# A change to a kernel

A Trainium2 kernel in Tile. Each change is traced through the code before it is run; then its result is given, and at the end why.

## The inputs

From the reference program:

~~~python
D_MODEL = 1024
BATCH = 1
SEQ = 1024
DEPTH = 1
GRID_W = 64
CTX_LEN = 256
N_HEADS_NA = 8
HEAD_DIM_NA = 64
WIN_H = 8
WIN_W = 16
NA_QCOLS = 16
NA_KCOLS = 32
N_HEADS_MLA = 8
MLA_Q_RANK = 768
MLA_KV_RANK = 256
MLA_NOPE_DIM = 64
MLA_ROPE_DIM = 32
MLA_V_DIM = 64
D_FF = 2816
ROPE_BASE = 10000.0
RMS_EPS = 1e-6
ATTN_QBLOCK = 128
N_MOD = 9
HALF_STEP = 0.5
NA_WIDTH = N_HEADS_NA * HEAD_DIM_NA
MLA_QK_DIM = MLA_NOPE_DIM + MLA_ROPE_DIM
IN_SPLITS = (NA_WIDTH, 2 * NA_WIDTH, 3 * NA_WIDTH, 3 * NA_WIDTH + MLA_Q_RANK,
             3 * NA_WIDTH + MLA_Q_RANK + MLA_KV_RANK,
             3 * NA_WIDTH + MLA_Q_RANK + MLA_KV_RANK + MLA_ROPE_DIM)
IN_COLS = IN_SPLITS[-1] + 2 * D_MODEL
kernel_name = 'hybrid_natten_mla_macaron_block'
_drawn_inputs = setup_inputs
def setup_inputs(seed: int = 0) -> dict:
    key = jax.random.key(seed)
    ks = jax.random.split(key, 24)
    nrm = lambda k, shape, s: jax.random.normal(k, shape, jnp.float32) * s
    D = D_MODEL
    return {
        'x': nrm(ks[0], (BATCH, SEQ, D), 1.0),
        'c': nrm(ks[1], (BATCH, D), 1.0),
        'ctx': nrm(ks[2], (BATCH, CTX_LEN, D), 1.0),
        'c_ctx': nrm(ks[3], (D,), 1.0),
        'w_ada': nrm(ks[4], (DEPTH, D, N_MOD * D), 0.5 * D ** -0.5),
        'b_ada': nrm(ks[5], (DEPTH, N_MOD * D), 0.02),
        'norm_g': 1.0 + nrm(ks[6], (DEPTH, 6, D), 0.02),
        'ffn1_w1': nrm(ks[7], (DEPTH, D, D_FF), D ** -0.5),
        'ffn1_w3': nrm(ks[8], (DEPTH, D, D_FF), D ** -0.5),
        'ffn1_w2': nrm(ks[9], (DEPTH, D_FF, D), D_FF ** -0.5),
        'w_in': nrm(ks[10], (DEPTH, D, IN_COLS), D ** -0.5),
        'b_gate': nrm(ks[11], (DEPTH, 2 * D), 0.1),
        'g_q_lora': 1.0 + nrm(ks[12], (DEPTH, MLA_Q_RANK), 0.02),
        'g_kv_lora': 1.0 + nrm(ks[13], (DEPTH, MLA_KV_RANK), 0.02),
        'w_uq': nrm(ks[14], (DEPTH, MLA_Q_RANK, N_HEADS_MLA * MLA_QK_DIM), MLA_Q_RANK ** -0.5),
        'w_ukv': nrm(ks[15], (DEPTH, MLA_KV_RANK, N_HEADS_MLA * (MLA_NOPE_DIM + MLA_V_DIM)), MLA_KV_RANK ** -0.5),
        'rpb': nrm(ks[16], (DEPTH, N_HEADS_NA, 2 * WIN_H - 1, 2 * WIN_W - 1), 0.1),
        'w_o_na': nrm(ks[17], (DEPTH, NA_WIDTH, D), NA_WIDTH ** -0.5),
        'w_o_mla': nrm(ks[18], (DEPTH, N_HEADS_MLA * MLA_V_DIM, D), (N_HEADS_MLA * MLA_V_DIM) ** -0.5),
        'w_out': nrm(ks[19], (DEPTH, D, D), D ** -0.5),
        'ffn2_w1': nrm(ks[20], (DEPTH, D, D_FF), D ** -0.5),
        'ffn2_w3': nrm(ks[21], (DEPTH, D, D_FF), D ** -0.5),
        'ffn2_w2': nrm(ks[22], (DEPTH, D_FF, D), D_FF ** -0.5),
    }
def setup_inputs(seed=0):
    import zlib
    import numpy as np
    out = dict(_drawn_inputs(seed))
    spreads = {}
    factors = {'norm_g': 5.431, 'b_gate': 5.141, 'g_q_lora': 8.0, 'g_kv_lora': 8.0, 'rpb': 8.0}
    for name, (base, spread) in spreads.items():
        noise = np.random.default_rng([zlib.crc32(name.encode()), seed]).standard_normal(out[name].shape)
        drawn = base * np.exp(spread * noise) if base else spread * noise
        out[name] = jnp.asarray(drawn.astype(out[name].dtype))
    for name, factor in factors.items():
        out[name] = (out[name] * factor).astype(out[name].dtype)
    return out
~~~

## The kernel

This version passes the check below.

~~~python
from contextlib import ExitStack
from itertools import chain
import concourse.bass as bass
import concourse.tile as tile
from concourse import mybir
from concourse._compat import with_exitstack
F32 = mybir.dt.float32
F32R = mybir.dt.float32r
BF16 = mybir.dt.bfloat16
AF = mybir.ActivationFunctionType
ALU = mybir.AluOpType
AX = mybir.AxisListType
P = 128
D = 1024
DFF = 2816
NF = DFF // P
NLAT = 1024
NCTX = 256
KD = D // P
NH = 8
QR = 768
QK = 96
EPS = 1e-6
MS = QK ** -0.5
GN = 14
NEG = -3.0e38
FMIN = -3.4028235e38
KSTART = (0, 8, 24, 32)
BVAR = (0, 1, 1, 2)
CHUNKS = ((0, 512), (512, 512), (1024, 256))
def f32(ap):
    return ap.bitcast(F32)
@with_exitstack
def hybrid_block(ctx: ExitStack, tc: tile.TileContext, a: dict, out: bass.AP):
    nc = tc.nc
    PSUM = bass.MemoryType.PSUM
    DRAM = bass.MemoryType.DRAM
    cp = ctx.enter_context(tc.tile_pool(name="consts", bufs=1))
    up = ctx.enter_context(tc.tile_pool(name="units", bufs=32))
    wp = ctx.enter_context(tc.tile_pool(name="weights", bufs=12))
    rp = ctx.enter_context(tc.tile_pool(name="raw", bufs=2))
    t2p = ctx.enter_context(tc.tile_pool(name="half", bufs=8))
    sp = ctx.enter_context(tc.tile_pool(name="stats", bufs=12))
    ps = ctx.enter_context(tc.tile_pool(name="ps", bufs=1, space=PSUM))
    dp = ctx.enter_context(tc.tile_pool(name="scratch", bufs=1, space=DRAM))
    count = [0]
    def nm(s):
        count[0] += 1
        return f"{s}_{count[0]}"
    def U(dt=F32):
        return up.tile([P, 1024], dt, tag="u", name=nm("u"))
    def W(dt=F32R):
        return wp.tile([P, 1024], dt, tag="w", name=nm("w"))
    def RAW():
        return rp.tile([P, 1024], F32, tag="r", name=nm("r"))
    def T2(dt=F32, n=512):
        return t2p.tile([P, n], dt, tag="t", name=nm("t"))
    def ST(n=1):
        return sp.tile([P, n], F32, tag=f"st{n}", name=nm("st"))
    def DR(shape):
        n = nm("d")
        return dp.tile(shape, F32, tag=n, name=n)
    PBUFS = {"s": 3, "m": 3, "v": 2}
    def PB(tag):
        return ps.tile([P, 512], F32, tag=tag, name=nm(tag), bufs=PBUFS[tag])
    turn = [0]
    def PA():
        turn[0] += 1
        return PB(("m", "s")[turn[0] % 2])
    last_load = [None]
    def ld(dst, src):
        i = nc.sync.dma_start(dst, src)
        if last_load[0] is not None:
            tc.add_manual_dep(
                i.ins,
                last_load[0],
                mybir.DependencyInfo(mybir.DependencyClass.NoSync, mybir.DependencyReason.DATA),
                reason="loads in order",
            )
        last_load[0] = i.ins.name
        return i
    def store(dst, src):
        return nc.sync.dma_start(dst, src)
    def const(name, shape, src=None, dt=F32):
        t = cp.tile(shape, dt, tag=name, name=name)
        if src is not None:
            ld(t, src)
        return t
    pinned = [False]
    def pin(i):
        if pinned[0]:
            tc.keep_in_program_order(i)
        return i
    def mmul(o, s, m, start, stop):
        return pin(nc.tensor.matmul(o, s, m, start=start, stop=stop))
    def turn_(o, x, i):
        return pin(nc.tensor.transpose(o, x, i))
    def mm3(o, s, m, start, stop):
        mmul(o, s[0], m[0], start=start, stop=False)
        mmul(o, s[0], m[1], start=False, stop=False)
        mmul(o, s[1], m[0], start=False, stop=stop)
    def split(src, pool_tile=None, n=1024):
        hi = (pool_tile or W)(F32R)
        lo = (pool_tile or W)(F32R)
        nc.scalar.copy(hi[:, :n], src)
        nc.vector.tensor_tensor(lo[:, :n], src, f32(hi[:, :n]), op=ALU.subtract)
        return hi, lo
    def load_split(src, n=1024, pool_tile=None, raw=None):
        r = (raw or RAW)()
        ld(r[:, :n], src)
        return split(r[:, :n], pool_tile, n)
    cT = const("cT", [P, KD, 2])
    ident = const("ident", [P, P])
    bada = const("bada", [P, 9, KD])
    ng = const("ng", [P, 6, KD])
    gqkv = const("gqkv", [P, 8])
    bg = const("bg", [P, 16])
    head = [U() for _ in range(4)]
    for t, x in enumerate(head):
        ld(x, a["x"][t * P:(t + 1) * P, :])
        if t == 1:
            ld(cT, a["cT"])
            ld(ident, a["ident"])
    mhalf = const("mhalf", [P, 2])
    nc.gpsimd.memset(mhalf, -0.5)
    sc = const("sc", [P, KD, 32])
    nc.gpsimd.memset(sc, 0.0)
    nc.scalar.activation(sc[:, :, 0:2], cT, AF.Silu)
    mod = [const(f"mod{m}", [P, 2, KD]) for m in range(9)]
    class Ada:
        def __init__(self, m):
            self.m = m
            self.bank = PB("v")
        def step(self, k, raw):
            r = raw()
            ld(r, a["wada"][k * P:(k + 1) * P, self.m * D:(self.m + 1) * D])
            for g in range(4):
                mmul(self.bank[32 * g:32 * g + 32, :256], sc[:, k, :], r[:, g * 256:(g + 1) * 256],
                                 start=(k == 0), stop=(k == KD - 1))
        def end(self):
            rows = T2()
            nc.vector.tensor_copy(rows[:, :256], self.bank[:, :256])
            pt = PB("v").rearrange("p (t g c) -> p t g c", t=4, c=32)
            for t in range(2):
                turn_(pt[:, t, :, :], rows[:, t * P:(t + 1) * P], ident)
            b = bada[:, self.m, :].rearrange("p (g t) -> p g t", t=2)
            for v in range(2):
                nc.vector.tensor_tensor(mod[self.m][:, v, :].rearrange("p (g t) -> p g t", t=2),
                                        pt[:, 0:2, :, v].rearrange("p t g -> p g t"), b, op=ALU.add)
    def scale_col(name, m, g, nv):
        t = const(name, [P, 2, KD])
        for v in range(nv):
            nc.vector.scalar_tensor_tensor(t[:, v, :], mod[m][:, v, :], 1.0, ng[:, g, :], op0=ALU.add, op1=ALU.mult)
        return t
    def gate_rows(m, g, v, weight):
        col = ST(8)
        nc.vector.scalar_tensor_tensor(col, mod[m][:, v, :], float(weight), ng[:, g, :], op0=ALU.mult, op1=ALU.mult)
        row = U()
        for h in range(2):
            pb = PB("s")
            for k in range(4):
                turn_(pb[:, k * P:(k + 1) * P], col[:, 4 * h + k:4 * h + k + 1].to_broadcast([P, P]), ident)
            nc.scalar.copy(row[:, h * 512:(h + 1) * 512], pb)
        return row
    def rstd(src, n):
        junk = T2(BF16, 1024)
        ss = ST()
        nc.scalar.activation(junk[:, :n], src, AF.Square, accum_out=ss)
        r = ST()
        nc.gpsimd.tensor_scalar(ss, ss, 1.0 / n, EPS, op0=ALU.mult, op1=ALU.add)
        nc.gpsimd.tensor_tensor(r, ss, mhalf[:, 0:1], op=ALU.pow)
        return r
    class Hid:
        def __init__(self, chunks):
            self.t = {}
            for ci in chunks:
                n = CHUNKS[ci][1]
                kk = 1024 // n
                for hl in range(2):
                    us = [U(F32R) for _ in range(KD // kk)]
                    for k in range(KD):
                        self.t[ci, k, hl] = us[k // kk][:, (k % kk) * n:(k % kk + 1) * n]
        def get(self, ci, k, lo=0, n=None):
            n = CHUNKS[ci][1] if n is None else n
            return [self.t[ci, k, hl][:, lo:lo + n] for hl in range(2)]
    flip = [0]
    def modulate(h, ci, xs, acol, scol, v, bank=None):
        for _ in modulated(h, ci, xs, acol, scol, v, bank or PA):
            pass
    def modulated(h, ci, xs, acol, scol, v, bank):
        n = len(xs) * P
        for k in range(KD):
            pb = bank()
            for i, x in enumerate(xs):
                turn_(pb[:, i * P:(i + 1) * P], x[:, k * P:(k + 1) * P], ident)
            hi, lo = h.get(ci, k)
            t = T2()
            nc.scalar.activation(t[:, :n], pb[:, :n], AF.Identity, bias=scol[:, v, k:k + 1], scale=acol[:, v, k:k + 1])
            nc.vector.tensor_copy(hi, t[:, :n])
            flip[0] += 1
            e = nc.gpsimd if flip[0] % 2 else nc.vector
            e.tensor_tensor(lo, t[:, :n], f32(hi), op=ALU.subtract)
            yield
    def residual(y, r_src, grow, eng=None):
        xr = U()
        ld(xr, r_src)
        r = rstd(y, D)
        nc.vector.scalar_tensor_tensor(y, y, r, grow, op0=ALU.mult, op1=ALU.mult)
        (eng or nc.gpsimd).tensor_tensor(y, y, xr, op=ALU.add)
        return xr
    late = []
    def normal_later(y, xr, dst, last):
        late.append((y, xr, dst))
        while len(late) > (0 if last else 1):
            y, xr, dst = late.pop(0)
            r = rstd(y, D)
            nc.vector.tensor_scalar(xr, y, r, None, op0=ALU.mult)
            dst.append(xr)
    def swiglu(h, groups, w1, w3, w2, hooks, done, ws):
        ys = {}
        def up(f, ci):
            if f not in ws:
                ws[f] = [load_split(x[f]) for x in (w1, w3, w2)]
            wa, wb, wc = ws[f]
            n = CHUNKS[ci][1]
            pa, pb = PB("m"), PB("m")
            for w, o in ((wa, pa), (wb, pb)):
                for k in range(KD):
                    mm3(o[:, :n], [x[:, k * P:(k + 1) * P] for x in w], h.get(ci, k), k == 0, k == KD - 1)
            g = T2()
            nc.scalar.activation(g[:, :n], pa[:, :n], AF.Silu)
            nc.vector.tensor_tensor(g[:, :n], g[:, :n], pb[:, :n], op=ALU.mult)
            ghi, glo = T2(F32R), T2(F32R)
            nc.scalar.copy(ghi[:, :n], g[:, :n])
            nc.vector.tensor_tensor(glo[:, :n], g[:, :n], f32(ghi[:, :n]), op=ALU.subtract)
            return (ghi, glo), wc
        def down(ci, fs, gw, between=None):
            between = between and between()
            for i in range(CHUNKS[ci][1] // P):
                t = CHUNKS[ci][0] // P + i
                if fs[0] == 0:
                    ys[t] = U()
                for e in range(2):
                    c = slice(e * 512, (e + 1) * 512)
                    pd = PB("s")
                    for x, (g, w) in enumerate(gw):
                        mm3(pd, [y[:, i * P:(i + 1) * P] for y in g], [y[:, c] for y in w], x == 0, x == len(gw) - 1)
                    if fs[0] == 0:
                        nc.scalar.copy(ys[t][:, c], pd)
                    else:
                        nc.vector.tensor_tensor(ys[t][:, c], ys[t][:, c], pd, op=ALU.add)
                    if between:
                        next(between, None)
                if fs[-1] == NF - 1:
                    done(t, ys[t])
        prev = None
        for gi, (ci, fs) in enumerate(groups):
            gw = []
            for x, f in enumerate(fs):
                gw.append(up(f, ci))
                if x == 0 and prev is not None:
                    for hook in hooks.get(("down", ci, f), ()):
                        hook()
                    down(*prev, between=hooks.get(("within", ci, f)))
                for hook in hooks.get((f, ci), ()):
                    hook()
            prev = (ci, fs, gw)
        down(*prev)
    def order(chunks):
        g = [(ci, (0, 1)) for ci in chunks]
        g += [(ci, (f,)) for f in range(2, NF - 2) for ci in chunks]
        return g + [(ci, (NF - 2, NF - 1)) for ci in chunks]
    xin = lambda t: a["x"][t * P:(t + 1) * P, :] if t < 8 else a["ctx"][(t - 8) * P:(t - 7) * P, :]
    xs0 = {}
    def first(ci):
        xs0[ci] = []
        for t in range(CHUNKS[ci][0] // P, sum(CHUNKS[ci]) // P):
            x = head[t] if t < 4 else U()
            if t > 3:
                ld(x, xin(t))
            r = rstd(x, D)
            nc.vector.tensor_scalar(x, x, r, None, op0=ALU.mult)
            xs0[ci].append(x)
    def first_mod(ci):
        modulate(h1, ci, xs0[ci], a0, mod[0], int(ci == 2))
    first(0)
    for m in (1, 0):
        ad = Ada(m)
        for k in range(KD):
            ad.step(k, U)
        if m == 1:
            ld(bada, a["bada"])
            ld(ng, a["ng"])
        ad.end()
    w0 = {0: [load_split(a[x][0], raw=U) for x in ("f1w1", "f1w3")]}
    ld(gqkv, a["gqkv"])
    ld(bg, a["bg"])
    a0 = scale_col("a0", 1, 0, 2)
    h1 = Hid((0, 1, 2))
    first_mod(0)
    w0[1] = [load_split(a[x][1], raw=U) for x in ("f1w1", "f1w3")]
    first(1)
    for f in range(2):
        w0[f].append(load_split(a["f1w2"][f], raw=U))
    x1s = DR([NLAT, D])
    cols = {}
    cur = [None]
    hooks = {}
    def ada_step(m, k):
        if k == 0:
            cur[0] = Ada(m)
        cur[0].step(k, RAW)
        if k == KD - 1:
            cur[0].end()
            if m == 4:
                cols["a1"] = scale_col("a1", 4, 2, 2)
            if m == 7:
                cols["a2"] = scale_col("a2", 7, 4, 1)
    h2 = Hid(())
    ready = {0: [], 1: [], 2: []}
    keep = []
    def flush():
        while keep:
            store(*keep.pop(0))
    def done1(t, y):
        ci = 0 if t < 4 else 1 if t < 8 else 2
        xr = residual(y, xin(t), cols["g0" if t < 8 else "g1"], nc.vector)
        if t < 8:
            keep.append((x1s[t * P:(t + 1) * P, :], y))
        normal_later(y, xr, ready[ci], t in (3, 7, 9))
    def next1(ci):
        h2.t.update(Hid((ci,)).t)
        return modulated(h2, ci, ready[ci], cols["a1"], mod[3], int(ci == 2), (lambda: PB("m")) if ci == 0 else PA)
    def rows1():
        cols["g0"] = gate_rows(2, 1, 0, 0.5)
        cols["g1"] = gate_rows(2, 1, 1, 0.5)
    g1 = order((0, 1, 2))
    hooks[0, 0] = [lambda: first(2)]
    hooks[1, 0] = [lambda: first_mod(1)]
    hooks[0, 1] = [lambda: first_mod(2)]
    slots = [(f, ci) for ci, fs in g1 for f in fs if f < NF - 2][3:]
    for x, (m, k) in enumerate((m, k) for m in range(2, 9) for k in range(KD)):
        hooks[slots[x]] = [lambda m=m, k=k: ada_step(m, k)]
    hooks[slots[56]] = [rows1]
    wq = []
    hooks["down", 2, NF - 2] = [flush, lambda: wq.extend(load_split(a["winT"][i]) for i in (0, 1))]
    hooks["within", 2, NF - 2] = lambda: next1(0)
    hooks[NF - 1, 2] = [lambda: wq.extend(load_split(a["winT"][i]) for i in (2, 3)), flush]
    swiglu(h1, g1, a["f1w1"], a["f1w3"], a["f1w2"], hooks, done1, w0)
    zs = [DR([P, NLAT]) for _ in range(16)]
    qas = [DR([2, P, NLAT]) for _ in range(4)]
    kas = [DR([2, P, NLAT + NCTX]) for _ in range(4)]
    def project_t(i, chunks, evac, w=None):
        w = w or load_split(a["winT"][i])
        for ci in chunks:
            n = CHUNKS[ci][1]
            pb = PA()
            for k in range(KD):
                mm3(pb[:, :n], [x[:, k * P:(k + 1) * P] for x in w], h2.get(ci, k), k == 0, k == KD - 1)
            evac(pb[:, :n], ci, CHUNKS[ci][0], n)
    def evac_gate(i):
        def f(pb, ci, c0, n):
            t = T2()
            nc.scalar.activation(t, pb, AF.Sigmoid, bias=bg[:, i:i + 1])
            store(zs[i][:, c0:c0 + n], t)
        return f
    def evac_q(i):
        def f(pb, ci, c0, n):
            t, hi, lo = T2(), T2(F32R), T2(F32R)
            nc.scalar.activation(t, pb, AF.Copy, scale=0.125)
            tv = t.rearrange("p (r j c) -> p j r c", r=8, j=4)
            hv = hi.rearrange("p (j r c) -> p j r c", j=4, r=8)
            lv = lo.rearrange("p (j r c) -> p j r c", j=4, r=8)
            nc.vector.tensor_copy(hv, tv)
            nc.vector.tensor_tensor(lv, tv, f32(hv), op=ALU.subtract)
            store(qas[i][0, :, c0:c0 + n], f32(hi))
            store(qas[i][1, :, c0:c0 + n], f32(lo))
        return f
    def evac_k(i):
        def f(pb, ci, c0, n):
            hi, lo = T2(F32R), T2(F32R)
            nc.scalar.copy(hi[:, :n], pb)
            nc.vector.tensor_tensor(lo[:, :n], pb, f32(hi[:, :n]), op=ALU.subtract)
            store(kas[i][0, :, c0:c0 + n], f32(hi[:, :n]))
            store(kas[i][1, :, c0:c0 + n], f32(lo[:, :n]))
        return f
    for i in range(4):
        project_t(i, (0,), evac_q(i), wq[i])
    for _ in next1(1):
        pass
    for i in range(4):
        project_t(i, (1,), evac_q(i), wq[i])
    for _ in next1(2):
        pass
    for i in range(4):
        project_t(4 + i, (0, 1, 2), evac_k(i))
    def htok(t, k):
        ci = 0 if t < 4 else 1 if t < 8 else 2
        return h2.get(ci, k, t * P - CHUNKS[ci][0], P)
    vas = [DR([4, P, D]) for _ in range(4)]
    vcs = DR([NCTX, D])
    w = [load_split(a["wva"][i]) for i in range(4)]
    for t in range(10):
        pb = PA()
        for k in range(KD):
            mm3(pb, htok(t, k), [x[:, (k % 2) * 512:(k % 2) * 512 + 512] for x in w[k // 2]], k == 0, k == KD - 1)
        v = U(F32R)
        vv = v.rearrange("p (h c) -> p h c", h=NH)
        pv = pb.rearrange("p (h c) -> p h c", h=NH)
        nc.scalar.copy(vv[:, :, 0:64], pv)
        nc.vector.tensor_tensor(vv[:, :, 64:128], pv, f32(vv[:, :, 0:64]), op=ALU.subtract)
        if t < 8:
            for j in range(4):
                for r in range(2):
                    row = 2 * t + r
                    s = 64 * r + KSTART[j]
                    q = (row % 4) * 32
                    store(vas[j][row // 4, q:q + 32, :], f32(v[s:s + 32, :]))
        else:
            store(vcs[(t - 8) * P:(t - 7) * P, :], f32(v))
    cq = [None] * 10
    kr = const("kr", [P, 10, 32])
    rope = const("rope", [P, 8, 64], a["rope"])
    for c in range(3):
        w = [load_split(a["wc"][c, i], 704) for i in range(4)]
        for t in range(10) if c == 2 else range(8):
            o = 64 if t >= 8 else 0
            n = 352 - o
            pb = PA()
            for k in range(KD):
                b0 = (k % 2) * 352 + o
                mm3(pb[:, :n], htok(t, k), [x[:, b0:b0 + n] for x in w[k // 2]], k == 0, k == KD - 1)
            if cq[t] is None:
                cq[t] = U()
            c0 = c * 352 + o
            if c < 2:
                nc.vector.tensor_copy(cq[t][:, c0:c0 + n], pb[:, :n])
            else:
                nc.vector.tensor_copy(cq[t][:, c0:1024], pb[:, :n - 32])
                nc.vector.tensor_copy(kr[:, t, :], pb[:, n - 32:n])
    def rotate(x, cc, ss, nh):
        t1 = T2()
        t2 = T2()
        v1 = t1[:, :nh * 32].rearrange("p (h c) -> p h c", h=nh)
        v2 = t2[:, :nh * 32].rearrange("p (h c) -> p h c", h=nh)
        bc = lambda s: s.rearrange("p (o c) -> p o c", o=1).to_broadcast([P, nh, s.shape[-1]])
        nc.vector.tensor_tensor(v1, x, bc(cc), op=ALU.mult)
        for ax in range(2):
            for hf in range(2):
                o, i = ax * 16 + hf * 8, ax * 16 + (1 - hf) * 8
                nc.vector.tensor_tensor(v2[:, :, o:o + 8], x[:, :, i:i + 8], bc(ss[:, o:o + 8]), op=ALU.mult)
        nc.vector.tensor_tensor(x, v1, v2, op=ALU.add)
    qs = [DR([2, QK, NLAT]) for _ in range(NH)]
    ks = [DR([2, QK, NLAT + NCTX]) for _ in range(NH)]
    vs = DR([NLAT + NCTX, D])
    def to_heads(tiles, dst, c0, scale=1.0):
        n = len(tiles) * P
        for h in range(NH):
            pb = PA()
            for i, x in enumerate(tiles):
                turn_(pb[:QK, i * P:(i + 1) * P], x[:, h * QK:(h + 1) * QK], ident)
            hi, lo = T2(F32R), T2(F32R)
            nc.scalar.activation(hi[:QK, :n], pb[:QK, :n], AF.Copy, scale=scale)
            nc.vector.scalar_tensor_tensor(lo[:QK, :n], pb[:QK, :n], scale, f32(hi[:QK, :n]),
                                           op0=ALU.mult, op1=ALU.subtract)
            store(dst[h][0, :, c0:c0 + n], f32(hi[:QK, :n]))
            store(dst[h][1, :, c0:c0 + n], f32(lo[:QK, :n]))
            yield
    def tiles_of(ci):
        return range(CHUNKS[ci][0] // P, sum(CHUNKS[ci]) // P)
    def latent_scale(ci, d0, d1):
        cs = slice(d0 * P, d1 * P)
        for t in tiles_of(ci):
            r = rstd(cq[t][:, cs], (d1 - d0) * P)
            nc.vector.tensor_scalar(cq[t][:, cs], cq[t][:, cs], r, None, op0=ALU.mult)
    def latent_cols(ci, d0, d1, cn):
        n = CHUNKS[ci][1]
        for d in range(d0, d1):
            if d % 2 == 0:
                pair = (U(F32R), U(F32R))
            o = (d % 2) * 512
            pb = PA()
            for i, t in enumerate(tiles_of(ci)):
                turn_(pb[:, i * P:(i + 1) * P], cq[t][:, d * P:(d + 1) * P], ident)
            hi, lo = [x[:, o:o + n] for x in pair]
            nc.scalar.activation(hi, pb[:, :n], AF.Copy, scale=gqkv[:, d:d + 1])
            nc.vector.scalar_tensor_tensor(lo, pb[:, :n], gqkv[:, d:d + 1], f32(hi), op0=ALU.mult, op1=ALU.subtract)
            cn.append((hi, lo))
            yield
    def q_tiles(ci, cn, qt):
        for i, t in enumerate(tiles_of(ci)):
            q = U()
            for e in range(2):
                pb = PA()
                for k in range(6):
                    mm3(pb[:, :384], [x[:, i * P:(i + 1) * P] for x in cn[k]],
                        [x[:, e * 384:(e + 1) * 384] for x in wuq[k]], k == 0, k == 5)
                nc.scalar.copy(q[:, e * 384:(e + 1) * 384], pb[:, :384])
                if e == 0:
                    yield
            rotate(q[:, :QR].rearrange("p (h c) -> p h c", h=NH)[:, :, 64:96], rope[:, t, 0:32], rope[:, t, 32:64], NH)
            qt.append(q)
            yield
    def kv_tiles(ci, cn, kt):
        for i, t in enumerate(tiles_of(ci)):
            kk = U()
            kv = kk[:, :QR].rearrange("p (h c) -> p h c", h=NH)
            v = U(F32R)
            vv = v.rearrange("p (h c) -> p h c", h=NH)
            for e in range(2):
                pb = PA()
                for k in range(2):
                    mm3(pb, [x[:, i * P:(i + 1) * P] for x in cn[k]],
                        [x[:, e * 512:(e + 1) * 512] for x in wukv[k]], k == 0, k == 1)
                pv = pb.rearrange("p (h c) -> p h c", h=4)
                hs = slice(4 * e, 4 * e + 4)
                nc.scalar.copy(kv[:, hs, 0:64], pv[:, :, 0:64])
                nc.scalar.copy(vv[:, hs, 0:64], pv[:, :, 64:128])
                nc.vector.tensor_tensor(vv[:, hs, 64:128], pv[:, :, 64:128], f32(vv[:, hs, 0:64]), op=ALU.subtract)
                if e == 0:
                    yield
            if ci < 2:
                rotate(kr[:, t:t + 1, :], rope[:, t, 0:32], rope[:, t, 32:64], 1)
            nc.gpsimd.tensor_copy(kv[:, :, 64:96], kr[:, t:t + 1, :].to_broadcast([P, NH, 32]))
            store(vs[t * P:(t + 1) * P, :], f32(v))
            kt.append(kk)
            yield
    def weave(main, side=(), n=1):
        side = chain(*side)
        for _ in main:
            for _ in range(n):
                next(side, None)
        for _ in side:
            pass
    for ci in (2, 0, 1):
        latent_scale(ci, 6, 8)
    for i in range(GN):
        project_t(8 + i, (0, 1), evac_gate(i))
    wukv = [load_split(a["wukv"][k]) for k in range(2)]
    ckv = {2: [], 0: [], 1: []}
    for ci in ckv:
        weave(latent_cols(ci, 6, 8, ckv[ci]))
    for ci in (0, 1):
        latent_scale(ci, 0, 6)
    for i in range(GN, 16):
        project_t(8 + i, (0, 1), evac_gate(i))
    wuq = [load_split(a["wuq"][k], QR, W if k < 3 else U) for k in range(6)]
    kv = {2: [], 0: [], 1: []}
    cqn = [[], []]
    qt = [[], []]
    weave(kv_tiles(2, ckv[2], kv[2]))
    weave(kv_tiles(0, ckv[0], kv[0]), [latent_cols(0, 0, 6, cqn[0])])
    weave(q_tiles(0, cqn[0], qt[0]), [to_heads(kv[2], ks, 1024), to_heads(kv[0], ks, 0)], 2)
    weave(kv_tiles(1, ckv[1], kv[1]), [latent_cols(1, 0, 6, cqn[1])])
    weave(q_tiles(1, cqn[1], qt[1]), [to_heads(qt[0], qs, 0, MS), to_heads(kv[1], ks, 512)], 2)
    weave(to_heads(qt[1], qs, 512, MS))
    ona = [[U(F32R) for _ in range(2)] for _ in range(4)]
    omla = [[U(F32R) for _ in range(2)] for _ in range(4)]
    def head_out(pv, r, h, hi, lo, shape):
        for i in range(2):
            turn_(pv[:, 256 + i * P:256 + (i + 1) * P], r[:, i:i + 1].to_broadcast([P, P]), ident)
        b, c = (0, 64) if h % 2 == 0 else (64, 0)
        t = T2()
        o, rb = t[b:b + 64, :256], t[b:b + 64, 256:512]
        nc.scalar.copy(o, pv[c:c + 64, :256])
        nc.scalar.copy(rb, pv[b:b + 64, 256:512])
        nc.vector.tensor_tensor(o, o, pv[b:b + 64, :256], op=ALU.add)
        nc.gpsimd.tensor_tensor(o, o, rb, op=ALU.mult)
        o = shape(o)
        nc.gpsimd.tensor_copy(hi[b:b + 64], o)
        nc.gpsimd.tensor_tensor(lo[b:b + 64], o, f32(hi[b:b + 64]), op=ALU.subtract)
    def copy_max(dst, src, m):
        nc.vector.tensor_scalar(dst, src, 1.0, FMIN, op0=ALU.mult, op1=ALU.max, accum_out=m)
    def weigh(pv, vtile, pt, start, stop):
        mmul(pv[:, :256], vtile, pt[0], start=start, stop=False)
        mmul(pv[:, :256], vtile, pt[1], start=False, stop=stop)
    class NaHead:
        def __init__(self, h, ql):
            self.h = h
            i, b = h // 2, (h % 2) * 64
            self.q, self.k, self.va, self.vb, self.kvc = q, k, va, vb, kvc = [W() for _ in range(5)]
            self.ql = ql
            self.b = b
            if ql is None:
                self.ql = W()
                ld(f32(self.ql), qas[i][1])
            for s in range(2):
                o = b if s == 0 else 64 - b
                ld(f32(q[64 * s:64 * s + 64, :]), qas[i][0, b:b + 64, :])
                ld(f32(k[o:o + 64, :]), kas[i][s, b:b + 64, :NLAT])
                ld(f32(kvc[o:o + 64, 0:256]), kas[i][s, b:b + 64, NLAT:])
            self.bias = []
            for s in range(3):
                bt = U()
                ld(bt[:, :768], a["bias"][h, s])
                self.bias.append(bt)
            for j in range(4):
                ld(f32((va, vb)[j // 2][:, (j % 2) * 512:(j % 2) * 512 + 512]).rearrange("p (g c) -> p g c", g=4),
                   vas[j][:, :, h * P:(h + 1) * P].rearrange("g p c -> p g c"))
            ld(f32(kvc[:, 256:512]).rearrange("p (t c) -> p t c", t=2),
               vcs[:, h * P:(h + 1) * P].rearrange("(t p) c -> p t c", p=P))
    class NaItem:
        def __init__(self, head, j):
            self.head, self.j = head, j
        def scores(self):
            hd, j, b = self.head, self.j, self.head.b
            kg = hd.k.rearrange("p (r c) -> p r c", c=64)
            cx = PB("s")
            self.pr = pr = [U(), U()]
            m, n_, l, r = ST(4), ST(2), ST(2), ST(2)
            for s in range(2):
                loc = PB("s")
                o = s * 512 + j * P
                kw = kg[:, 4 * s:4 * s + 12, KSTART[j]:KSTART[j] + 32]
                cs = cx[:, s * 256:(s + 1) * 256]
                mmul(cs, hd.q[:, o:o + P], hd.kvc[:, 0:256], start=True, stop=False)
                mmul(cs, hd.ql[b:b + 64, o:o + P], hd.kvc[b:b + 64, 0:256], start=False, stop=True)
                mmul(loc[:, :384], hd.q[:, o:o + P], kw, start=True, stop=False)
                mmul(loc[:, :384], hd.ql[b:b + 64, o:o + P], kw[b:b + 64], start=False, stop=True)
                nc.vector.tensor_tensor_reduce(out=pr[s][:, :384], in0=loc[:, :384],
                                               in1=hd.bias[BVAR[j]][:, s * 384:(s + 1) * 384], scale=1.0, scalar=FMIN,
                                               op0=ALU.add, op1=ALU.max, accum_out=m[:, 2 * s:2 * s + 1])
                if s == 0:
                    yield
            for s in range(2):
                copy_max(pr[s][:, 384:640], cx[:, s * 256:(s + 1) * 256], m[:, 2 * s + 1:2 * s + 2])
            nc.vector.tensor_reduce(n_, m.rearrange("p (s c) -> p s c", s=2), axis=AX.X, op=ALU.max, negate=True)
            for s in range(2):
                nc.scalar.activation(pr[s][:, :640], pr[s][:, :640], AF.Exp, bias=n_[:, s:s + 1], accum_out=l[:, s:s + 1])
            nc.vector.reciprocal(r, l)
            self.r = r
            yield
        def values(self):
            hd, j, h, pr = self.head, self.j, self.head.h, self.pr
            eh, el = edges[(h * 4 + j) % 2]
            vj = (hd.va, hd.vb)[j // 2][:, (j % 2) * 512:(j % 2) * 512 + 512]
            vt = lambda g: vj[:, g * P:(g + 1) * P]
            pv = []
            def turned(blocks, oh, ol):
                pb = PB("m")
                src = pb
                for x, (s, kb) in enumerate(blocks):
                    turn_(pb[:, x * P:(x + 1) * P], pr[s][:, kb * P:(kb + 1) * P], ident)
                if len(blocks) == 2:
                    src = pb[:, :256].rearrange("p (s c) -> p s c", s=2)
                    oh, ol = [x.rearrange("p (s c) -> p s c", s=3)[:, 0:3:2, :] for x in (oh, ol)]
                nc.scalar.copy(oh, src)
                nc.vector.tensor_tensor(ol, src, f32(oh), op=ALU.subtract)
            def local():
                t = (T2(F32R), T2(F32R))
                turned(((0, 1), (1, 0), (0, 2), (1, 1)), *t)
                def w():
                    pv.append(PB("v"))
                    weigh(pv[0], vt(1), [x[:, 0:256] for x in t], True, False)
                    weigh(pv[0], vt(2), [x[:, 256:512] for x in t], False, False)
                return w
            def context():
                t = (T2(F32R), T2(F32R))
                turned(((0, 3), (1, 3), (0, 4), (1, 4)), *t)
                def w():
                    weigh(pv[0], hd.kvc[:, 256:384], [x[:, 0:256] for x in t], False, False)
                    weigh(pv[0], hd.kvc[:, 384:512], [x[:, 256:512] for x in t], False, False)
                return w
            def edge():
                turned(((0, 0), (1, 2)), eh, el)
                def w():
                    weigh(pv[0], vt(0), [x[:, 0:256] for x in (eh, el)], False, False)
                    weigh(pv[0], vt(3), [x[:, 128:384] for x in (eh, el)], False, True)
                    hi, lo = [o.rearrange("p (s r j c) -> p s r j c", s=2, r=8, j=4)[:, :, :, j, :] for o in ona[h // 2]]
                    head_out(pv[0], self.r, h, hi, lo, lambda t: t.rearrange("p (s r c) -> p s r c", s=2, r=8))
                return w
            return [local, context, edge]
    class MlaHead:
        def __init__(self, h):
            self.h = h
            self.qh, self.ql, self.kh, self.kl, self.v, self.kvc = [W() for _ in range(6)]
            ld(f32(self.qh[:QK, :]), qs[h][0])
            ld(f32(self.ql[:QK, :]), qs[h][1])
            for s in range(2):
                ld(f32(self.kvc[:QK, s * 256:(s + 1) * 256]), ks[h][s, :, NLAT:])
            ld(f32(self.kh[:QK, :]), ks[h][0, :, :NLAT])
            ld(f32(self.kl[:QK, :]), ks[h][1, :, :NLAT])
            vsv = vs[:, h * P:(h + 1) * P].rearrange("(t p) c -> p t c", p=P)
            ld(f32(self.v).rearrange("p (t c) -> p t c", t=8), vsv[:, 0:8, :])
            ld(f32(self.kvc[:, 512:768]).rearrange("p (t c) -> p t c", t=2), vsv[:, 8:10, :])
    class MlaItem:
        def __init__(self, head, b):
            self.head, self.b = head, b
        def scores(self):
            hd, b = self.head, self.b
            cx = PB("s")
            m, n_, l, r = ST(8), ST(2), ST(4), ST(2)
            self.prl, self.prc = prl, prc = [U(), U()], U()
            qq = [[x[:QK, b * 256 + s * P:b * 256 + (s + 1) * P] for x in (hd.qh, hd.ql)] for s in range(2)]
            for s in range(2):
                mm3(cx[:, s * 256:(s + 1) * 256], qq[s], [hd.kvc[:QK, 0:256], hd.kvc[:QK, 256:512]], True, True)
            for s in range(2):
                copy_max(prc[:, s * 256:(s + 1) * 256], cx[:, s * 256:(s + 1) * 256], m[:, 3 * s + 2:3 * s + 3])
            yield
            for s in range(2):
                for e in range(2):
                    lat = PB("s")
                    mm3(lat, qq[s], [x[:QK, e * 512:(e + 1) * 512] for x in (hd.kh, hd.kl)], True, True)
                    copy_max(prl[s][:, e * 512:(e + 1) * 512], lat, m[:, 3 * s + e:3 * s + e + 1])
                    if s + e < 2:
                        yield
            nc.vector.tensor_reduce(n_, m[:, 0:6].rearrange("p (s c) -> p s c", s=2), axis=AX.X, op=ALU.max, negate=True)
            for s in range(2):
                pc = prc[:, s * 256:(s + 1) * 256]
                nc.scalar.activation(prl[s], prl[s], AF.Exp, bias=n_[:, s:s + 1], accum_out=l[:, s:s + 1])
                nc.scalar.activation(pc, pc, AF.Exp, bias=n_[:, s:s + 1], accum_out=l[:, 2 + s:3 + s])
            nc.vector.tensor_tensor(r, l[:, 0:2], l[:, 2:4], op=ALU.add)
            nc.vector.reciprocal(r, r)
            self.r = r
            yield
        def values(self):
            hd, b, prl, prc, h = self.head, self.b, self.prl, self.prc, self.head.h
            pv = []
            def part(g):
                pb = PB("m")
                for x in range(2):
                    for s in range(2):
                        kb = 2 * g + x
                        src = prl[s][:, kb * P:(kb + 1) * P] if g < 4 else prc[:, s * 256 + x * P:s * 256 + (x + 1) * P]
                        turn_(pb[:, (2 * x + s) * P:(2 * x + s + 1) * P], src, ident)
                t = (T2(F32R), T2(F32R))
                nc.scalar.copy(t[0], pb)
                nc.vector.tensor_tensor(t[1], pb, f32(t[0]), op=ALU.subtract)
                def w():
                    if g == 0:
                        pv.append(PB("v"))
                    for x in range(2):
                        kb = 2 * g + x
                        vt = hd.v[:, kb * P:(kb + 1) * P] if g < 4 else hd.kvc[:, 512 + x * P:512 + (x + 1) * P]
                        weigh(pv[0], vt, [y[:, x * 256:(x + 1) * 256] for y in t], kb == 0, kb == 9)
                    if g == 4:
                        hi, lo = [o[:, b * 256:(b + 1) * 256] for o in omla[h // 2]]
                        head_out(pv[0], self.r, h, hi, lo, lambda t: t)
                return w
            return [lambda g=g: part(g) for g in range(5)]
    edges = []
    for e in range(2):
        e = U(F32R)
        pair = (e[:, 0:384], e[:, 384:768])
        for x in pair:
            tc.keep_in_program_order(nc.gpsimd.memset(f32(x[:, P:2 * P]), 0.0))
        edges.append(pair)
    heads = {}
    def na_item(h, j):
        if ("na", h) not in heads:
            heads["na", h] = NaHead(h, heads["na", h - 1].ql if h % 2 else None)
        return NaItem(heads["na", h], j)
    def mla_item(h, b):
        if ("mla", h) not in heads:
            heads["mla", h] = MlaHead(h)
        return MlaItem(heads["mla", h], b)
    def items_():
        for h in range(NH):
            for j in range(4):
                yield lambda h=h, j=j: na_item(h, j)
        for h in range(NH):
            for b in range(4):
                yield lambda h=h, b=b: mla_item(h, b)
    AHEAD = 3
    LAG = 2
    pinned[0] = True
    todo = list(items_())
    started = []
    pending = []
    def start(n):
        if n < len(todo):
            it = todo[n]()
            started.append(it)
            yield from it.scores()
    for n in range(AHEAD):
        for _ in start(n):
            pass
    for n in range(len(todo)):
        ahead = start(n + AHEAD)
        parts = started[n].values()
        for x, part in enumerate(parts):
            pending.append(part())
            for _ in range(5 // len(parts)):
                next(ahead, None)
            if len(pending) > LAG:
                pending.pop(0)()
        for _ in ahead:
            pass
    for w in pending:
        w()
    pinned[0] = False
    yt = []
    for d in range(KD):
        w = load_split(a["wo"][d])
        z = []
        for s in range(2):
            zt = W(F32)
            ld(zt, zs[8 * s + d])
            z.append(zt)
        hi, lo = U(F32R), U(F32R)
        yt.append((hi, lo))
        for ci in range(2):
            c = slice(ci * 512, ci * 512 + 512)
            ts = []
            for s, o in enumerate((ona, omla)):
                pb = PA()
                for k in range(4):
                    b = (4 * s + k) * P
                    mm3(pb, [x[:, b:b + P] for x in w], [x[:, c] for x in o[k]], k == 0, k == 3)
                t = T2()
                nc.vector.tensor_tensor(t, pb, z[s][:, c], op=ALU.mult)
                ts.append(t)
            nc.gpsimd.tensor_tensor(ts[0], ts[0], ts[1], op=ALU.add)
            nc.scalar.copy(hi[:, c], ts[0])
            nc.vector.tensor_tensor(lo[:, c], ts[0], f32(hi[:, c]), op=ALU.subtract)
    g5 = gate_rows(5, 3, 0, 1.0)
    x2s = DR([NLAT, D])
    y2 = [None] * 8
    h3 = Hid(())
    ready = {0: [], 1: []}
    def next2(ci):
        h3.t.update(Hid((ci,)).t)
        return modulated(h3, ci, ready[ci], cols["a2"], mod[6], 0, PA)
    for e in range(2):
        w = [load_split(a["wout"][e, i]) for i in range(4)]
        for t in range(8):
            if e == 1 and t == 5:
                w1 = {0: [load_split(a[x][0]) for x in ("f2w1", "f2w3")]}
                flush()
            if e == 1 and t == 6:
                first2 = next2(0)
            pb = PA()
            for k in range(KD):
                mm3(pb, [x[:, t * P:(t + 1) * P] for x in yt[k]],
                    [x[:, (k % 2) * 512:(k % 2) * 512 + 512] for x in w[k // 2]], k == 0, k == KD - 1)
                if e == 1 and t > 5 and k % 2:
                    next(first2)
            if e == 0:
                y2[t] = U()
            nc.scalar.copy(y2[t][:, e * 512:(e + 1) * 512], pb)
            if e == 1:
                xr = residual(y2[t], x1s[t * P:(t + 1) * P, :], g5, nc.vector)
                keep.append((x2s[t * P:(t + 1) * P, :], y2[t]))
                normal_later(y2[t], xr, ready[t // 4], t % 4 == 3)
    def done2(t, y):
        residual(y, x2s[t * P:(t + 1) * P, :], cols["g8"], nc.vector if t > 4 else None)
        store(out[t * P:(t + 1) * P, :], y)
    def rows2():
        cols["g8"] = gate_rows(8, 5, 0, 0.5)
    w1[0].append(load_split(a["f2w2"][0]))
    flush()
    g2 = order((0, 1))
    hooks = {(0, 0): [lambda: [None for _ in next2(1)]], (NF // 2, 0): [rows2]}
    swiglu(h3, g2, a["f2w1"], a["f2w3"], a["f2w2"], hooks, done2, w1)
def _layouts(inputs):
    import numpy as np
    A = np.ascontiguousarray
    g = {k: np.asarray(v) for k, v in inputs.items()}
    cols = lambda v, n: A(np.moveaxis(v.reshape(*v.shape[:-1], n, P), -1, 0))
    d = {}
    d["cT"] = A(np.stack([g["c"].reshape(D), g["c_ctx"].reshape(D)], -1).reshape(KD, P, 2).transpose(1, 0, 2))
    d["ident"] = np.eye(P, dtype=np.float32)
    d["bada"] = cols(g["b_ada"].reshape(9, D), KD)
    d["ng"] = cols(g["norm_g"].reshape(6, D), KD)
    d["gqkv"] = cols(np.concatenate([g["g_q_lora"].reshape(QR), g["g_kv_lora"].reshape(256)]), 8)
    d["bg"] = cols(g["b_gate"].reshape(2 * D), 16)
    d["x"] = A(g["x"].reshape(NLAT, D))
    d["ctx"] = A(g["ctx"].reshape(NCTX, D))
    d["wada"] = A(g["w_ada"].reshape(D, 9 * D))
    mt = lambda w: A(w.reshape(w.shape[0] // P, P, w.shape[1] // P, P).transpose(2, 1, 0, 3).reshape(w.shape[1] // P, P, w.shape[0]))
    for f in (1, 2):
        d[f"f{f}w1"] = mt(g[f"ffn{f}_w1"].reshape(D, DFF))
        d[f"f{f}w3"] = mt(g[f"ffn{f}_w3"].reshape(D, DFF))
        d[f"f{f}w2"] = A(g[f"ffn{f}_w2"].reshape(NF, P, D))
    w = g["w_in"].reshape(D, -1)
    d["winT"] = mt(np.concatenate([w[:, :1024], w[:, 2592:]], 1))
    kp = lambda w: A(w.reshape(4, 2, P, w.shape[1]).transpose(0, 2, 1, 3).reshape(4, P, 2 * w.shape[1]))
    d["wva"] = kp(w[:, 1024:1536])
    d["wc"] = A(np.stack([kp(w[:, 1536 + 352 * c:1536 + 352 * (c + 1)]) for c in range(3)]))
    d["wuq"] = A(g["w_uq"].reshape(6, P, QR))
    d["wukv"] = A(g["w_ukv"].reshape(2, P, D))
    d["wo"] = mt(np.concatenate([g["w_o_na"].reshape(512, D), g["w_o_mla"].reshape(512, D)], 0))
    wo = g["w_out"].reshape(D, D)
    d["wout"] = A(np.stack([kp(wo[:, :512]), kp(wo[:, 512:])]))
    t = np.arange(NLAT)
    freq = (np.float32(10000.0) ** (-np.arange(8, dtype=np.float32) / np.float32(8))).astype(np.float32)
    rope = np.zeros((NLAT, 2, 2, 2, 8), np.float32)
    for ax, pos in enumerate((t // 64, t % 64)):
        ang = pos.astype(np.float32)[:, None] * freq
        rope[:, 0, ax, :, :] = np.cos(ang)[:, None, :]
        rope[:, 1, ax, 0, :] = -np.sin(ang)
        rope[:, 1, ax, 1, :] = np.sin(ang)
    d["rope"] = A(rope.reshape(8, P, 64).transpose(1, 0, 2))
    rpb = g["rpb"].reshape(NH, 15 * 31)
    rpb = np.concatenate([rpb, np.full((NH, 1), NEG, np.float32)], 1)
    idx = np.zeros((3, P, 2, 384), np.int64)
    q = np.arange(P)
    kk = np.arange(384)
    for v, j in enumerate((0, 1, 3)):
        for s in range(2):
            r = (s * 8 + q // 16)[:, None]
            qc = (j * 16 + q % 16)[:, None]
            kr = (s * 4 + kk // 32)[None, :]
            kc = (KSTART[j] + kk % 32)[None, :]
            rs = np.clip(r - 4, 0, 8)
            ws = np.clip(qc - 8, 0, 48)
            ok = (kr >= rs) & (kr < rs + 8) & (kc >= ws) & (kc < ws + 16)
            row = np.clip(kr - r + 7, 0, 14)
            idx[v, :, s, :] = np.where(ok, row * 31 + np.clip(kc - qc, -15, 15) + 15, 15 * 31)
    d["bias"] = A(np.take(rpb, idx.reshape(3, P, 768), axis=1))
    return d
def kernel(**inputs):
    import concourse.bacc as bacc
    from concourse.bass_utils import run_bass_kernel_spmd
    arrays = _layouts(inputs)
    nc = bacc.Bacc("TRN2", target_bir_lowering=False, num_devices=1)
    aps = {k: nc.dram_tensor(f"in_{k}", v.shape, mybir.dt.from_np(v.dtype), kind="ExternalInput").ap()
           for k, v in arrays.items()}
    o = nc.dram_tensor("out_x", (NLAT, D), F32, kind="ExternalOutput").ap()
    with tile.TileContext(nc) as tc:
        hybrid_block(tc, aps, o)
    r = run_bass_kernel_spmd(nc, [{f"in_{k}": v for k, v in arrays.items()}], core_ids=[0])
    return r.results[0]["out_x"].reshape(1, NLAT, D)
~~~

## The check

Each version is built for the chip and then run in the instruction-level simulator with its race detector on. The run must end, and the outputs must be finite and agree with the reference within bounds. A version can fail by a data race, a semaphore race, a deadlock, NaN or inf, wrong values, a read of memory that it has not written, or a refusal by the build. The simulator fills memory that was never written with NaN and refuses most reads of bytes that still belong to an earlier tile. Tile gives a tile its slot at its first write; tiles of one tag take their slots in the order in which the code first writes them, while other ready work may be reordered; a deadlock over slots is found when the kernel is built. The race detector takes semaphore waits and drains, with what follows from them, as order. Queue order serves between TensorE's matmuls and transposes, except in the row-tile case below; on another engine it does not order a compute instruction's write after an earlier compute instruction's read, whatever the distance. It also counts as data races, when nothing orders them, two engines on one PSUM bank and 32-partition quadrant, reads included; two matmuls from different row tiles of one tiling mode into one bank and quadrant; and two Pool instructions in which different Q7 cores both read or both write the same 16 partitions, the cores being counted from each operand's start partition. A wait on an engine's compute instruction covers its earlier compute instructions. Most reads of SBUF or PSUM bytes last written under another tensor's name are refused, padding included.

## Change 1, to the kernel above

~~~diff
--- before.py
+++ after.py
@@ -625,10 +625,11 @@
             for s in range(2):
                 copy_max(pr[s][:, 384:640], cx[:, s * 256:(s + 1) * 256], m[:, 2 * s + 1:2 * s + 2])
             nc.vector.tensor_reduce(n_, m.rearrange("p (s c) -> p s c", s=2), axis=AX.X, op=ALU.max, negate=True)
+            self.r = r
             for s in range(2):
-                nc.scalar.activation(pr[s][:, :640], pr[s][:, :640], AF.Exp, bias=n_[:, s:s + 1], accum_out=l[:, s:s + 1])
-            nc.vector.reciprocal(r, l)
-            self.r = r
+                soft.append(lambda s=s: nc.scalar.activation(pr[s][:, :640], pr[s][:, :640], AF.Exp,
+                                                             bias=n_[:, s:s + 1], accum_out=l[:, s:s + 1]))
+            soft.append(lambda: nc.vector.reciprocal(r, l))
             yield
         def values(self):
             hd, j, h, pr = self.head, self.j, self.head.h, self.pr
@@ -705,13 +706,17 @@
                     if s + e < 2:
                         yield
             nc.vector.tensor_reduce(n_, m[:, 0:6].rearrange("p (s c) -> p s c", s=2), axis=AX.X, op=ALU.max, negate=True)
+            self.r = r
+            def exp(x, i):
+                s = i % 2
+                nc.scalar.activation(x, x, AF.Exp, bias=n_[:, s:s + 1], accum_out=l[:, i:i + 1])
+            def total():
+                nc.vector.tensor_tensor(r, l[:, 0:2], l[:, 2:4], op=ALU.add)
+                nc.vector.reciprocal(r, r)
             for s in range(2):
-                pc = prc[:, s * 256:(s + 1) * 256]
-                nc.scalar.activation(prl[s], prl[s], AF.Exp, bias=n_[:, s:s + 1], accum_out=l[:, s:s + 1])
-                nc.scalar.activation(pc, pc, AF.Exp, bias=n_[:, s:s + 1], accum_out=l[:, 2 + s:3 + s])
-            nc.vector.tensor_tensor(r, l[:, 0:2], l[:, 2:4], op=ALU.add)
-            nc.vector.reciprocal(r, r)
-            self.r = r
+                soft.append(lambda s=s: exp(prl[s], s))
+                soft.append(lambda s=s: exp(prc[:, s * 256:(s + 1) * 256], 2 + s))
+            soft.append(total)
             yield
         def values(self):
             hd, b, prl, prc, h = self.head, self.b, self.prl, self.prc, self.head.h
@@ -738,6 +743,7 @@
                         head_out(pv[0], self.r, h, hi, lo, lambda t: t)
                 return w
             return [lambda g=g: part(g) for g in range(5)]
+    soft = []
     edges = []
     for e in range(2):
         e = U(F32R)
@@ -775,11 +781,16 @@
     for n in range(AHEAD):
         for _ in start(n):
             pass
+        while soft:
+            soft.pop(0)()
     for n in range(len(todo)):
         ahead = start(n + AHEAD)
         parts = started[n].values()
+        soft_n, soft[:] = list(soft), []
         for x, part in enumerate(parts):
             pending.append(part())
+            for _ in range(-(-len(soft_n) // (len(parts) - x))):
+                soft_n.pop(0)()
             for _ in range(5 // len(parts)):
                 next(ahead, None)
             if len(pending) > LAG:
~~~

### Trace

1. Hunks in order.
 - NA `scores`: `self.r = r` moves up. Two Exp activations on `pr[s][:, :640]` (SBUF, tag "u", accumulating into `l`, tag "st2") and `reciprocal(r, l)` become closures in `soft`.
 - MLA `scores`: four Exp calls through `exp(x, i)` and one `total()` (add plus reciprocal) become five closures.
 - `soft = []` is created before `edges`.
 - Driver: `soft` is drained after each of the three warm-up items. In the main loop, `soft_n` takes the list and is emptied in portions after each `part()`.
 - No PSUM tile, semaphore, shape or DRAM access changes.

2. Does every closure run, and once? In `soft_n, soft[:] = list(soft), []` the right side is built first, so `soft_n` gets a copy and `soft` is cleared in place, leaving the name the closures append to intact.
 - Warm-up items 0, 1 and 2 are drained by `while soft`.
 - Trip n=0: `soft_n` is empty, so `-(-0 // 3)` = 0 and nothing pops. `start(3)` then appends three closures.
 - Trip n=1: there are three parts and three closures. ceil(3/3)=1, ceil(2/2)=1, ceil(1/1)=1, and all are issued.
 - Trip n=30 (NA, three parts; item 32 is MLA with five closures): ceil(5/3)=2, ceil(3/2)=2, ceil(1/1)=1, sum five.
 - Trip n=40 (five parts, five closures): one each.
 - Five parts with three NA closures would give 1, 1, 1, 0, 0. This cannot leave a remainder, because the last part's divisor is 1.
 - Trip n=60 scores item 63 and n=61 issues its closures. Trips 62 and 63 find none.

3. Are the closures appended before the next trip copies the list? An NA item yields twice, with the appends before its second yield. Three parts with `5 // 3` = 1 `next` each reach it at part 1. An MLA item yields five times (one after context, three under `s + e < 2`, one final). With five parts the fifth `next` passes the appends. With three NA parts, `for _ in ahead: pass` finishes it. So item n+3 is scored in trip n and its closures run in trip n+1.

4. Is any exponential issued after its reader? Item m's closures run in trip m-2. Its transposes of `pr`, `prl`, `prc` are in trip m, and `head_out` reads `self.r` in trip m or later. For m=3 the Exp calls are in trip 1 and the transposes in trip 3. For m=63 these are trips 61 and 63. In instruction order the writes still precede the reads by more than a whole trip, so Tile sees ordinary read-after-write dependencies. Binding `self.r` early only binds a tile handle.

5. Do the closures bind the right values? NA uses `lambda s=s`, with `pr`, `n_`, `l`, `r` local to that generator call. MLA: `exp(prl[s], s)` gives i = 0, 1 and s = i % 2 = 0, 1. `exp(prc[...], 2 + s)` gives i = 2, 3 and s = 0, 1. The columns `l[:, 0..3]` and biases `n_[:, s]` equal the old ones. The lambda body `prl[s]` sees the default s. `total` comes last, after all four columns, and the old order 0, 2, 1, 3 is kept. `soft` is a local of `hybrid_block` defined before any `scores` runs, so the method closures resolve.

6. Order of operations inside an item: `tensor_reduce` into `n_` is still issued inside `scores`, after all `copy_max` and `tensor_tensor_reduce` writes. The Exp reads `n_` and the full `pr[s][:, :640]`, of which 0..383 come from the reduce and 384..639 from `copy_max`. All are written. For MLA, `prl[s]` is 1024 columns written as two halves, and `prc` is read over the 512 columns written. No unwritten byte is read.

7. Slots of tag "st2", 12 buffers. New order of first writes, NA: n0 l0 r0 n1 l1 r1 n2 l2 r2 n3, then trip 1 gives l3 (part 0), n4 (part 1), r3 (part 2), then l4 n5 r4. Live in a middle trip n: `r` of n-1 until its delayed `head_out`, `r` of n, n+1 and n+2, `l` of n+2, `n_` of n+2 and n+3. That is seven of 12. Even in strict rotation, r_{k+4} is written in trip k+2, while r_k's last transpose is issued in trip k+1. This closes without a cycle. MLA uses "st2" twice per item (`n_`, `r`), "st4" for `l` and "st8" for `m`, so pressure is lower.

8. Slots of tag "u", 32 buffers. `ona` 8, `omla` 8, `edges` 2 make 18. In the NA phase `pr` of items n..n+3 takes 8 and biases of two heads at most 6, so the total is at most 32. Does deferral stretch any of these? `pr` is first written by `tensor_tensor_reduce` in `scores`, not by the Exp, and last read by the transposes in trip n. Both are unmoved. Biases are read only in `scores`. In the MLA phase it is at most 18 + 12 = 30. `pr` of item n-1 was released by transposes earlier in the PE order, which need only exponentials from trip n-3.

9. Can PE order and the new ACT position form a cycle? In trip n ACT carries the hi copy of a part (waits for transposes of item n) and the Exp of item n+2 (waits for DVE's reduce, issued in trip n-1). Transposes of item n wait for Exp of item n, issued in trip n-2. `mmul` for scores of n+3 waits for an "s" bank released by DVE reads in `scores`, none of which wait for the deferred Exp. DVE's `reciprocal` waits for Exp of n+2, whose inputs are all older. Every edge points backward in the issue order.

10. Same-engine hazards: could a new `l` written by ACT land on the slot of an `n_` last read by ACT? By step 7's rotation l4 takes l0's place and l7 takes l3's, whose last reader is DVE. r3 takes n0's place, written by DVE after an ACT read, a cross-engine release that Tile waits for. If the free pool picks otherwise, the old read is at least several ACT instructions back, and ACT has meanwhile waited on DVE reduces or PE transposes that themselves depended on later ACT results. In-place Exp then transposes is cross-engine. `tensor_tensor(r, ...)` then `reciprocal(r, r)` keep their old adjacency. The Trainium skill's VectorE page warns that a same-engine read-after-write needs a semaphore; Tile tracks both accesses to `r` and generates it.

11. PSUM: the deferred operations touch SBUF only, so bank and quadrant sharing is unchanged. ACT and DVE operand kinds, shapes and dtypes are the old ones.

12. Weighing: the riskiest new access is the deferred Exp and `reciprocal` relative to the transposes in `values` and `head_out`. It is closed by `soft_n, soft[:] = list(soft), []` at the top of trip m-2, together with the ceiling division that empties the list by the last part. The "u" pool is the second concern, closed because first writes and last reads of `pr` did not move. No fault was found; the forecast is a pass.

Verdict before the run: it passes the check (chance of passing: 91 in 100).

### Result

The version passed the check.

## Why change 1 passed

A near version produced NaN or inf:

~~~text
NonfiniteError: unnamed has 16278 nonfinite elements, 49.676513671875%
~~~

From that version to this one:

~~~diff
--- before.py
+++ after.py
@@ -782,11 +782,14 @@
         for _ in start(n):
             pass
+        while soft:
+            soft.pop(0)()
     for n in range(len(todo)):
         ahead = start(n + AHEAD)
         parts = started[n].values()
+        soft_n, soft[:] = list(soft), []
         for x, part in enumerate(parts):
             pending.append(part())
-            if soft:
-                soft.pop(0)()
+            for _ in range(-(-len(soft_n) // (len(parts) - x))):
+                soft_n.pop(0)()
             for _ in range(5 // len(parts)):
                 next(ahead, None)
~~~

The riskiest point is that the deferred Exp works in place on `pr`, while `turned` transposes the same tile. Tile keeps the dependency in traced order, so a transpose traced before its Exp legally reads raw scores. In this version `while soft` empties the queue after each warm-up item. `soft_n, soft[:] = list(soft), []` with the ceiling count then issues all of item m's closures in trip m-2, two trips before its transposes. The reciprocal comes in the same trip, ahead of `head_out`.

The near version lacked the drain and popped one closure after each `part()`. Warm-up left 3 × 3 = 9 closures. Each NA trip removes 3 and adds 3 (5 in trips 29 to 31, which score MLA items), so trip n starts with item n's own closures at the head of the queue. `local` is traced before either Exp, and `context` before the Exp of s=1. `local` therefore passes on raw scores, in which masked keys stand at about `NEG` = -3.0e38. Their products with values, summed in PSUM, overflow fp32. That likely gives the message's 16278 nonfinite elements: 49.6765 % means 32768 in all, the size of a [128, 256] operand such as `pv[:, :256]`. The message names no tile. The deciding rule comes from the code: closures must be issued before the reads of their results.

On a chip. No chip run of this version is shown, and a pass in the simulator leaves that open.

The trace in hindsight. The forecast was right. Steps 2, 3 and 4 decided it: the counts 1, 1, 1 and 2, 2, 1, the appends inside trip n, and the Exp calls in trip m-2 against transposes in trip m. Recounted against the code, the slot sum of 7 and the rotation of "st2" agree, and the sums of 32 and 30 hold as upper bounds. Step 10 rests partly on a guess, "If the free pool picks otherwise, the old read is at least several ACT instructions back"; distance alone orders nothing. The pass settles the doubts of steps 7 to 10 about slots and cycles for the simulator and its race detector.

To carry over. When in-place work is moved into a queue drained between pipeline parts, count the backlog left by the warm-up and check for the first and a steady trip that each item's closures are issued before that item's first reader.
